# A change to a kernel

A Trainium2 kernel in Tile. Each change is traced through the code before it is run; then its result is given, and at the end why.

## The inputs

From the reference program:

~~~python
D_MODEL = 1024
BATCH = 1
SEQ = 1024
DEPTH = 1
MIX_WIDTH = D_MODEL
FOX_WIDTH = MIX_WIDTH // 2
FOX_HEAD_DIM = 64
FOX_HEADS = FOX_WIDTH // FOX_HEAD_DIM
GLA_WIDTH = MIX_WIDTH - FOX_WIDTH
GLA_HEADS = 4
GLA_VAL_DIM = GLA_WIDTH // GLA_HEADS
GLA_KEY_DIM = GLA_VAL_DIM // 2
GLA_KEY_WIDTH = GLA_HEADS * GLA_KEY_DIM
GLA_GATE_RANK = 16
GLA_GATE_TEMP = 16.0
GLA_CHUNK = 64
Q_BLOCK = 128
D_FF = ((8 * D_MODEL // 3 + 255) // 256) * 256
LN_EPS = 1e-5
RMS_EPS = 1e-6
N_MOD = 6
DEEPNORM_ALPHA = (2.0 * DEPTH) ** 0.25
DEEPNORM_BETA = (8.0 * DEPTH) ** -0.25
IN_SPLITS = [
    FOX_WIDTH,
    FOX_WIDTH,
    FOX_WIDTH,
    FOX_HEADS,
    GLA_KEY_WIDTH,
    GLA_KEY_WIDTH,
    GLA_WIDTH,
    GLA_GATE_RANK,
    GLA_WIDTH,
]
IN_WIDTH = sum(IN_SPLITS)
kernel_name = "hymba_fox_gla_deepnorm_adaln_layer"
_drawn_inputs = setup_inputs
def setup_inputs(seed: int = 0) -> dict:
    key = jax.random.key(seed)
    ks = jax.random.split(key, 17)
    f32 = jnp.float32
    nrm = lambda k, shape, s: (jax.random.normal(k, shape, f32) * s)
    return {
        "x": nrm(ks[0], (BATCH, SEQ, D_MODEL), 1.0),
        "c": nrm(ks[1], (BATCH, D_MODEL), 1.0),
        "w_c": nrm(ks[2], (D_MODEL, N_MOD * D_MODEL), 0.3 * D_MODEL ** -0.5),
        "b_c": nrm(ks[3], (N_MOD * D_MODEL,), 0.02),
        "w_in": nrm(ks[4], (D_MODEL, IN_WIDTH), D_MODEL ** -0.5),
        "b_f": nrm(ks[5], (FOX_HEADS,), 0.1),
        "w_a2": nrm(ks[6], (GLA_GATE_RANK, GLA_KEY_WIDTH), GLA_GATE_RANK ** -0.5),
        "b_a": nrm(ks[7], (GLA_KEY_WIDTH,), 0.1),
        "g_gla": 1.0 + nrm(ks[8], (GLA_WIDTH,), 0.02),
        "w_o": nrm(ks[9], (MIX_WIDTH, D_MODEL), DEEPNORM_BETA * MIX_WIDTH ** -0.5),
        "ln1_g": 1.0 + nrm(ks[10], (D_MODEL,), 0.02),
        "ln1_b": nrm(ks[11], (D_MODEL,), 0.02),
        "w_gate": nrm(ks[12], (D_MODEL, D_FF), D_MODEL ** -0.5),
        "w_up": nrm(ks[13], (D_MODEL, D_FF), D_MODEL ** -0.5),
        "w_down": nrm(ks[14], (D_FF, D_MODEL), DEEPNORM_BETA * D_FF ** -0.5),
        "ln2_g": 1.0 + nrm(ks[15], (D_MODEL,), 0.02),
        "ln2_b": nrm(ks[16], (D_MODEL,), 0.02),
    }
def setup_inputs(seed=0):
    import zlib
    import numpy as np
    out = dict(_drawn_inputs(seed))
    spreads = {}
    factors = {'b_f': 27.486,
     'b_a': 4.432,
     'g_gla': 21.652,
     'ln1_g': 2.77,
     'ln1_b': 2.673,
     'ln2_g': 23.059,
     'ln2_b': 23.18}
    for name, (base, spread) in spreads.items():
        noise = np.random.default_rng([zlib.crc32(name.encode()), seed]).standard_normal(out[name].shape)
        drawn = base * np.exp(spread * noise) if base else spread * noise
        out[name] = jnp.asarray(drawn.astype(out[name].dtype))
    for name, factor in factors.items():
        out[name] = (out[name] * factor).astype(out[name].dtype)
    return out
~~~

## The kernel

This version passes the check below. Parts that the changes do not touch are left out, as marked.

~~~python
from contextlib import ExitStack
import concourse.bass as bass
import concourse.tile as tile
from concourse import bass_utils, mybir
from concourse.masks import make_identity
from concourse._compat import with_exitstack
F32 = mybir.dt.float32
F32R = mybir.dt.float32r
U8 = mybir.dt.uint8
I32 = mybir.dt.int32
AF = mybir.ActivationFunctionType
ALU = mybir.AluOpType
P = 128
D = 1024
S = 1024
NK = D // P
NT = S // P
FOX_H = 8
GLA_H = 4
GATE_TEMP = 16.0
D_FF = 2816
NF = D_FF // P
LN_EPS = 1e-5
RMS_EPS = 1e-6
ALPHA = 2.0 ** 0.25
C_FQ, C_FK, C_FV, C_FF = 0, 512, 1024, 1536
C_GQ, C_GK, C_GV, C_GA, C_GR = 1544, 1800, 2056, 2568, 2584
# ... lines 28 to 51 left out
):
    nc = tc.nc
    xr = x[0]
    outr = out[0]
    cp = ctx.enter_context(tc.tile_pool(name="consts", bufs=1))
    wp = ctx.enter_context(tc.tile_pool(name="weights", bufs=3))
    sp = ctx.enter_context(tc.tile_pool(name="slots", bufs=1))
    mp = ctx.enter_context(tc.tile_pool(name="small", bufs=2))
    pp = ctx.enter_context(tc.tile_pool(name="psum", bufs=1, space=bass.MemoryType.PSUM))
    dp = ctx.enter_context(tc.tile_pool(name="scratch", bufs=1, space=bass.MemoryType.DRAM))
    uid = [0]
    def nm(s):
        uid[0] += 1
        return f"{s}_{uid[0]}"
    def slot(i, shape=(1024,), dt=F32, name="t"):
        return sp.tile([P, *shape], dt, tag=f"s{i}", name=nm(name))
    def bank(tag, name="ps"):
        return pp.tile([P, 512], F32, tag=tag, name=nm(name))
    def wide(tag, name="pw"):
        return pp.tile([P, 1024], F32, tag=tag, name=nm(name))
    def wtile(kind, shape, dt):
        return wp.tile([P, *shape], dt, tag=kind, name=nm(kind))
    def split(dst_hi, dst_lo, src):
        nc.scalar.copy(dst_hi, src)
        nc.vector.tensor_tensor(dst_lo, src, dst_hi.bitcast(F32), op=ALU.subtract)
    def load_split(shape, src):
        raw = wtile("raw", shape, F32)
        nc.sync.dma_start(raw, src)
        hi = wtile("hi", shape, F32R)
        lo = wtile("lo", shape, F32R)
        split(hi, lo, raw)
        return hi, lo
    def mm3(ps, lh, ll, rh, rl, start, stop):
        nc.tensor.matmul(ps, lh, rh, start=start, stop=False)
        nc.tensor.matmul(ps, lh, rl, start=False, stop=False)
        nc.tensor.matmul(ps, ll, rh, start=False, stop=stop)
    def dump(name, ap):
        if dbg is not None and name in dbg:
            nc.sync.dma_start(dbg[name], ap)
    ident = cp.tile([P, P], F32, name="ident")
    make_identity(nc, ident)
    ones = cp.tile([P, P], F32, name="ones")
    nc.vector.memset(ones, 1.0)
    half_neg = cp.tile([P, 4], F32, name="half_neg")
    nc.vector.memset(half_neg, -0.5)
    vrows = cp.tile([64, P], F32, name="vrows")
    nc.vector.memset(vrows, 0.0)
    nc.sync.dma_start(vrows[48:56, :], c.rearrange("o (k p) -> (o k) p", p=P))
    nc.sync.dma_start(vrows[0:48, :], b_c.rearrange("(m p) -> m p", p=P))
    nc.sync.dma_start(vrows[56:58, :], b_a.rearrange("(m p) -> m p", p=P))
    vps = wide("w1", "vps")
    nc.tensor.transpose(vps[:, 0:64], vrows, ident[0:64, 0:64])
    cols = cp.tile([P, 64], F32, name="cols")
    nc.vector.tensor_copy(cols, vps[:, 0:64])
    mcol = cp.tile([P, 4, 8], F32, name="mcol")
    cmask_f = mp.tile([P, P], F32, tag="mh", name="cmask_f", bufs=1)
    nc.gpsimd.affine_select(
        cmask_f, ones, pattern=[[1, P]], compare_op=ALU.is_ge, fill=0.0, base=0, channel_multiplier=-1
    )
    cmask = cp.tile([P, P], U8, name="cmask")
    nc.vector.tensor_copy(cmask, cmask_f)
    wc_v = w_c.rearrange("(k p) (m n) -> p k m n", p=P, n=D)
    uh, ul = [], []
    sacc = [bank(f"b{i}", "sacc") for i in range(4)]
    w0 = wide("w0", "sacc")
    sacc += [w0[:, 0:512], w0[:, 512:1024]]
    for j in range(NK):
        js = slice(j * P, (j + 1) * P)
        wc = []
        for g in range(2):
# ... lines 122 to 127 left out
        wh, wl = load_split((384,), w_in[js, C_GQ : C_GQ + 384])
        acc = mp.tile([P, 2 * P], F32, tag="m1", name=nm("macc"))
# ... lines 130 to 147 left out
        uf = slot(29 + j % 2, name="uf")
# ... lines 149 to 151 left out
        hi = slot(2 * j, dt=F32R, name="uh")
# ... lines 153 to 161 left out
    gq = [slot(16, name="gq"), slot(17, name="gq")]
    gk = [slot(18, name="gk"), slot(19, name="gk")]
    for m in range(3):
        dst = [gq[0], gq[1], gk[0]][m]
        for h in range(2):
            hs = slice(h * 512, (h + 1) * 512)
            if m < 2:
                nc.scalar.mul(dst[:, hs], sacc[2 * m + h], 0.125)
            else:
                nc.scalar.copy(dst[:, hs], sacc[2 * m + h])
    if stop == "mod":
        for i in range(8):
            dump(f"uh{i}", uh[i].bitcast(F32)); dump(f"ul{i}", ul[i].bitcast(F32))
        dump("gq0", gq[0]); dump("gq1", gq[1]); dump("gk0", gk[0])
        return
    pb = [0]
    def pbank(n=4, first=0):
        pb[0] += 1
        return bank(f"b{first + pb[0] % n}", "acc")
    def proj_feat(col, dst, scale, nb):
        wv = w_in[:, col : col + P].rearrange("(k p) n -> p k n", p=P)
        wh, wl = load_split((NK, P), wv)
        for h in range(2):
            hs = slice(h * 512, (h + 1) * 512)
            ps = pbank(nb)
            for k in range(NK):
                mm3(ps, wh[:, k, :], wl[:, k, :], uh[k][:, hs], ul[k][:, hs], k == 0, k == NK - 1)
            if scale == 1.0:
                nc.scalar.copy(dst[:, hs], ps)
            else:
                nc.scalar.mul(dst[:, hs], ps, scale)
    def proj_tok(col, n, nb, evac):
        ws = []
        for g in range(2):
            wv = w_in[g * 512 : (g + 1) * 512, col : col + n].rearrange("(k p) n -> p k n", p=P)
            ws.append(load_split((4, n), wv))
        for t in range(NT):
            ts = slice(t * P, (t + 1) * P)
            ps = pbank(nb)
            for k in range(NK):
                wh, wl = ws[k // 4]
                nc.tensor.matmul(ps[:, 0:n], uh[k][:, ts], wh[:, k % 4, :], start=k == 0, stop=False)
                nc.tensor.matmul(ps[:, 0:n], uh[k][:, ts], wl[:, k % 4, :], start=False, stop=False)
                nc.tensor.matmul(ps[:, 0:n], ul[k][:, ts], wh[:, k % 4, :], start=False, stop=k == NK - 1)
            evac(t, ps)
    grow_d = dp.tile([2, D], F32, name="grow_d")
    def mod_rest(m):
        acc = slot(28 + (m - 2), name="wacc")
        for k in range(NK):
            raw = wtile("raw", (D,), F32)
            nc.sync.dma_start(raw, w_c[k * P : (k + 1) * P, m * D : (m + 1) * D])
            if k == 0:
                nc.vector.tensor_scalar(acc, raw, cols[:, 48:49], None, op0=ALU.mult)
            else:
                nc.vector.scalar_tensor_tensor(
                    acc, raw, cols[:, 48 + k : 49 + k], acc, op0=ALU.mult, op1=ALU.add
                )
        ps = wide("w1", "mps")
        if m in (3, 4):
            for j in range(NK):
                nc.tensor.matmul(ps[:, j : j + 1], acc[:, j * P : (j + 1) * P], ones[:, 0:1], start=True, stop=True)
            bias = cols[:, 8 * m : 8 * m + 8]
            if m == 3:
                nc.vector.tensor_tensor(mcol[:, 2, :], ps[:, 0:8], bias, op=ALU.add)
            else:
                nc.vector.scalar_tensor_tensor(mcol[:, 3, :], ps[:, 0:8], 1.0, bias, op0=ALU.add, op1=ALU.add)
        else:
            row = slot(32, name="grow")
            brow = slot(33, name="brow")
            nc.sync.dma_start(brow[0:1, :], b_c[m * D : (m + 1) * D].rearrange("(o n) -> o n", o=1))
            for h in range(2):
                hs = slice(h * 512, (h + 1) * 512)
                nc.tensor.matmul(ps[0:1, hs], ones[:, 0:1], acc[:, hs], start=True, stop=True)
            nc.vector.scalar_tensor_tensor(row[0:1, :], ps[0:1, :], 1.0, brow[0:1, :], op0=ALU.add, op1=ALU.add)
            i = 0 if m == 2 else 1
            nc.sync.dma_start(grow_d[i : i + 1, :], row[0:1, :])
    proj_feat(C_GK + 128, gk[1], 1.0, 4)
    gv = [slot(20 + i, (2, 512), name="gv") for i in range(4)]
    ga_tok = cp.tile([P, NT, 16], F32, name="ga_tok")
    def gv_t(t):
        return gv[t // 2][:, t % 2, :]
    def evac_gv0(t, ps):
        nc.scalar.copy(gv_t(t)[:, 0:264], ps[:, 0:264])
    def evac_gv1(t, ps):
        nc.scalar.copy(gv_t(t)[:, 264:512], ps[:, 0:248])
        nc.scalar.copy(ga_tok[:, t, :], ps[:, 248:264])
# ... lines 248 to 254 left out
    def gr_t(t):
        return gr[t // 2][:, t % 2, :]
    def evac_gr(h):
        def f(t, ps):
            nc.scalar.activation(gr_t(t)[:, h * 256 : (h + 1) * 256], ps[:, 0:256], AF.Silu)
            if h == 1:
                nc.gpsimd.tensor_tensor(gr_t(t), gr_t(t), ggb, op=ALU.mult)
        return f
# ... lines 263 to 265 left out
    mod_rest(5)
    def log_sigmoid(ps, bias, t0, t1, t2, n=P):
        nc.vector.tensor_scalar(t0[0:n], ps[0:n], bias, 0.0, op0=ALU.add, op1=ALU.min)
        nc.scalar.activation(t1[0:n], ps[0:n], AF.Abs, bias=bias, scale=1.0)
        nc.scalar.activation(t1[0:n], t1[0:n], AF.Exp, scale=-1.0)
        nc.vector.tensor_scalar(t2[0:n], t1[0:n], 1.0, None, op0=ALU.add)
        nc.vector.scalar_tensor_tensor(t1[0:n], t2[0:n], 1.0, t1[0:n], op0=ALU.subtract, op1=ALU.subtract)
        nc.scalar.activation(t2[0:n], t2[0:n], AF.Ln)
        nc.vector.tensor_tensor(t0[0:n], t0[0:n], t2[0:n], op=ALU.subtract)
        nc.vector.tensor_tensor(t0[0:n], t0[0:n], t1[0:n], op=ALU.add)
    wa2 = cp.tile([16, 256], F32, name="wa2")
    nc.sync.dma_start(wa2, w_a2)
    rmask = cp.tile([P, S], F32, tag="c4b", name="rmask")
    nc.gpsimd.memset(rmask, 1.0)
    nc.gpsimd.memset(rmask.rearrange("p (n t) -> p n t", t=64)[:, :, 0:1], 0.0)
    gbuf = cp.tile([P, 1024], F32, tag="c4a", name="gbuf")
# ... lines 282 to 284 left out
    ssq = cp.tile([P, 2, NT, 2], F32, name="ssq")
    rms = cp.tile([P, 2, NT, 2], F32, name="rms")
    dec = cp.tile([P, 2, 16], F32, name="dec")
    dec12 = cp.tile([P, 2, 8], F32, name="dec12")
# ... lines 289 to 292 left out
    nc.scalar.copy(gaT[0:16, :], gps[0:16, :])
    def ch(t, i):
        return t.rearrange("p (n c t) -> p n c t", c=2, t=64)[:, :, i, :]
    gtmp = []
    for p in range(2):
        t0, t1, t2 = [slot(28 + (0, 3)[p] + i, name="gt") for i in range(3)] if p == 0 else [
            slot(31, name="gt"), slot(32, name="gt"), None]
        gtmp.append([t0, t1, t2])
    def gla_prep(p):
        aps = wide("w0", "aps")
        for h in range(2):
            hs = slice(h * 512, (h + 1) * 512)
            nc.tensor.matmul(aps[:, hs], wa2[:, p * P : (p + 1) * P], gaT[0:16, hs], start=True, stop=True)
        t0, t1, t2 = gtmp[p]
        if t2 is None:
            t2 = slot(33, name="gt")
            gtmp[p][2] = t2
        log_sigmoid(aps, cols[:, 56 + p : 57 + p], t0, t1, t2)
        nc.vector.tensor_tensor_scan(t1, rmask, t0, 0.0, op0=ALU.mult, op1=ALU.add)
        bl = t1.rearrange("p (n t) -> p n t", t=64)[:, :, 63:64]
        nc.scalar.activation(t0, t1, AF.Exp, scale=1.0 / GATE_TEMP)
        nc.vector.tensor_tensor(gq[p], gq[p], t0, op=ALU.mult)
        nc.scalar.activation(t2, t1, AF.Exp, scale=-1.0 / GATE_TEMP)
        nc.vector.tensor_tensor(t2, gk[p], t2, op=ALU.mult)
        nc.scalar.activation(dec[:, p, :], bl.rearrange("p n t -> p (n t)"), AF.Exp, scale=1.0 / GATE_TEMP)
        nc.vector.tensor_tensor(
            t0.rearrange("p (n t) -> p n t", t=64),
            bl.broadcast_to([P, 16, 64]),
            t1.rearrange("p (n t) -> p n t", t=64),
            op=ALU.subtract,
        )
        nc.scalar.activation(t0, t0, AF.Exp, scale=1.0 / GATE_TEMP)
        nc.vector.tensor_tensor(gk[p], gk[p], t0, op=ALU.mult)
        d2 = dec[:, p, :].rearrange("p (n c) -> p n c", c=2)
        nc.vector.tensor_tensor(dec12[:, p, :], d2[:, :, 0], d2[:, :, 1], op=ALU.mult)
        nc.vector.tensor_copy(ch(t1, 0), ch(gk[p], 0))
        nc.vector.tensor_copy(ch(t1, 1), ch(t2, 1))
        nc.vector.tensor_tensor(
            ch(gk[p], 0), ch(gk[p], 0), d2[:, :, 1:2].broadcast_to([P, 8, 64]), op=ALU.mult
        )
        nc.vector.tensor_copy(ch(t0, 0), ch(gq[p], 0))
        nc.vector.tensor_tensor(
            ch(t0, 1), ch(gq[p], 1), d2[:, :, 0:1].broadcast_to([P, 8, 64]), op=ALU.mult
        )
    def gla_pair(p, n):
        q2, k3, ki = gtmp[p]
        ns = slice(n * P, (n + 1) * P)
        at = wide("w0", "at")
        for h in range(2):
            r = slice(64 * h, 64 * h + 64)
            for half, kk in ((0, ki), (1, k3)):
                nc.tensor.matmul(
                    at[:, 512 * h + 64 * half : 512 * h + 64 * half + 64],
                    kk[r, ns],
                    gq[p][r, n * P + 64 * half : n * P + 64 * half + 64],
                    start=True,
                    stop=True,
                )
            nc.vector.copy_predicated(am[n % 2][h], cmask, at[:, 512 * h : 512 * h + P])
        o = bank("b2", "o")
        if n > 0:
            nc.tensor.matmul(o[:, 0:256], q2[:, ns], st[p], start=True, stop=False)
        for h in range(2):
            vs = gv_t(n)[:, (2 * p + h) * P : (2 * p + h + 1) * P]
            nc.tensor.matmul(o[:, h * P : (h + 1) * P], am[n % 2][h], vs, start=(n == 0), stop=(n == 0 or h == 1))
        if n < NT - 1:
            kt = wide("w1", "kt")
            nc.tensor.transpose(kt[:, 0:P], gk[p][:, ns], ident)
            kts = mp.tile([P, P], F32, tag="kts", name=nm("kts"))
            nc.scalar.copy(kts, kt[:, 0:P])
            kv = bank("b3", "kv")
            nc.tensor.matmul(kv[:, 0:256], kts, gv_t(n)[:, 2 * p * P : (2 * p + 2) * P], start=True, stop=True)
            for h in range(2):
                r = slice(64 * h, 64 * h + 64)
                cs = slice(h * P, (h + 1) * P)
                nc.vector.scalar_tensor_tensor(
                    st[p][r, cs], st[p][r, cs], dec12[r, p, n : n + 1], kv[r, cs], op0=ALU.mult, op1=ALU.add
                )
        osb = mp.tile([P, 256], F32, tag="m1", name=nm("osb"))
        nc.scalar.copy(osb, o[:, 0:256])
        sq = mp.tile([P, P], F32, tag="mh", name=nm("sq"), bufs=1)
        for h in range(2):
            nc.scalar.activation(sq, o[:, h * P : (h + 1) * P], AF.Square, accum_out=ssq[:, p, n, h : h + 1])
        nc.vector.tensor_scalar(
            ssq[:, p, n, :], ssq[:, p, n, :], 1.0 / P, RMS_EPS, op0=ALU.mult, op1=ALU.add
        )
        nc.gpsimd.tensor_tensor(rms[:, p, n, :], ssq[:, p, n, :], half_neg[:, 0:2], op=ALU.pow)
        for h in range(2):
            g = gr_t(n)[:, (2 * p + h) * P : (2 * p + h + 1) * P]
            nc.vector.scalar_tensor_tensor(
                g, osb[:, h * P : (h + 1) * P], rms[:, p, n, h : h + 1], g, op0=ALU.mult, op1=ALU.mult
            )
    fqk = {}
    FQ_SLOT = {0: (34, 35), 1: (36, 37), 2: (28, 29), 3: (30, 31)}
    def proj_qk(hp):
        q = slot(FQ_SLOT[hp][0], name="fq")
        k = slot(FQ_SLOT[hp][1], name="fk")
        proj_feat(C_FQ + hp * P, q, 0.125, 2)
        proj_feat(C_FK + hp * P, k, 1.0, 2)
        fqk[hp] = (q, k)
    for p in range(2):
        gla_prep(p)
    for n in range(NT):
        for p in range(2):
            gla_pair(p, n)
    proj_qk(0)
    proj_qk(1)
    proj_qk(2)
    proj_qk(3)
    if stop == "gla":
        for i in range(4):
            dump(f"og{i}", gr[i])
            dump(f"fq{i}", fqk[i][0]); dump(f"fk{i}", fqk[i][1])
        return
    vst = [slot(16 + t, (FOX_H, 2, 64), dt=F32R, name="vst") for t in range(NT)]
    ff_tok = cp.tile([P, NT, 8], F32, name="ff_tok")
    def evac_fv(g):
        def f(t, ps):
            src = ps[:, 0:256].rearrange("p (h d) -> p h d", d=64)
            hi = vst[t][:, 4 * g : 4 * g + 4, 0, :]
            lo = vst[t][:, 4 * g : 4 * g + 4, 1, :]
            nc.scalar.copy(hi, src)
            nc.vector.tensor_tensor(lo, src, hi.bitcast(F32), op=ALU.subtract)
            if g == 1:
                nc.scalar.copy(ff_tok[:, t, :], ps[:, 256:264])
        return f
    proj_tok(C_FV, 256, 2, evac_fv(0))
    proj_tok(C_FV + 256, 264, 2, evac_fv(1))
    bf = cp.tile([8, 1], F32, name="bf")
# ... lines 422 to 425 left out
    f0, f1, f2 = slot(32, name="f0"), slot(33, name="f1"), cp.tile([P, S], F32, tag="c4b", name="f2")
    log_sigmoid(fps, bf, f0, f1, f2, n=8)
# ... lines 428 to 430 left out
    nd = cp.tile([40, S], F32R, tag="c4a", name="nd")
    nc.scalar.copy(nd[0:8], f1[0:8])
    nc.vector.tensor_tensor(nd[32:40], f1[0:8], nd[0:8].bitcast(F32), op=ALU.subtract)
    smask = cp.tile([P, S], F32, tag="c4b", name="smask")
# ... lines 435 to 448 left out
    yp_d = dp.tile([S, D], F32, name="yp_d")
# ... lines 450 to 461 left out
        ts = slice(t * P, (t + 1) * P)
        ps = bank("b3", "yg")
# ... lines 464 to 468 left out
        yt = wtile("raw", (512,), F32)
# ... lines 470 to 472 left out
    for par in range(2):
        a1, a2, b1, b2 = [slot(8 + 4 * par + i, dt=F32R, name="stk") for i in range(4)]
        z = 64 - 64 * par
        nc.gpsimd.memset(a2[z : z + 64].bitcast(F32), 0.0)
        nc.gpsimd.memset(b2[z : z + 64].bitcast(F32), 0.0)
        nc.gpsimd.memset(a2[z : z + 2].bitcast(F32), 1.0)
        nc.gpsimd.memset(b2[z : z + 4].bitcast(F32), -1.0)
        stk.append((a1, a2, b1, b2))
    def fox_stack(h):
        par = h % 2
        fq, fk = fqk[h // 2]
        a1, a2, b1, b2 = stk[par]
        r = slice(64 * par, 64 * par + 64)
        o = slice(64 - 64 * par, 128 - 64 * par)
        z = 64 - 64 * par
        nc.gpsimd.tensor_scalar(a1[r], fq[r], 1.0, 1.0, op0=ALU.mult, op1=ALU.mult)
        nc.gpsimd.tensor_scalar(b1[r], fk[r], 1.0, 1.0, op0=ALU.mult, op1=ALU.mult)
        nc.vector.tensor_tensor(a1[o], fq[r], a1[r].bitcast(F32), op=ALU.subtract)
        nc.vector.tensor_tensor(b2[r], fk[r], b1[r].bitcast(F32), op=ALU.subtract)
        nc.sync.dma_start(a2[r].bitcast(F32), a1[r].bitcast(F32))
        nc.sync.dma_start(b1[o].bitcast(F32), b1[r].bitcast(F32))
        for i in range(2):
            nc.sync.dma_start(a2[z + 2 + i : z + 3 + i].bitcast(F32), nd[32 * i + h : 32 * i + h + 1].bitcast(F32))
            nc.sync.dma_start(b2[z + i : z + i + 1].bitcast(F32), nd[32 * i + h : 32 * i + h + 1].bitcast(F32))
    PSLOT = (32, 33, 34, 35)
    pcount = [0]
    tcount = [0]
    def fox_pair(h, i, of):
        a1, a2, b1, b2 = stk[h % 2]
        n = (2 * i + 2) * P
        ps_ = []
        for j in range(2):
            qb = 2 * i + j
            qs = slice(qb * P, (qb + 1) * P)
            nk = (qb + 1) * P
            sc = wide(f"w{qb % 2}", "sc")
# ... lines 509 to 514 left out
            sm = mp.tile([P, 4], F32, tag="sm", name=nm("sm"), bufs=6)
# ... lines 516 to 551 left out
        tmp = mp.tile([P, 256], F32, tag="m1", name=nm("pvt"))
        nc.scalar.copy(tmp[r, :], pv[o, 0:256])
        nc.vector.tensor_tensor(of[r, i * 256 : (i + 1) * 256], pv[r, 0:256], tmp[r, :], op=ALU.add)
    ofh, ofl = [], []
# ... lines 556 to 558 left out
    for h in range(FOX_H):
        hp = h // 2
# ... lines 561 to 566 left out
        if h % 2 == 1:
            OS = {0: (36, 37), 1: (28, 29), 2: (30, 31), 3: (24, 25)}[hp]
# ... lines 569 to 575 left out
    if stop == "fox":
        for i in range(4):
            dump(f"oh{i}", ofh[i].bitcast(F32)); dump(f"ol{i}", ofl[i].bitcast(F32))
            dump(f"gh{i}", ogh[i].bitcast(F32)); dump(f"gl{i}", ogl[i].bitcast(F32))
        for i in range(8):
            t = slot(8 + i)
            nc.sync.dma_start(t, yp_d[i * P : (i + 1) * P, :])
            dump(f"yg{i}", t)
        return
    tc2 = [0]
    def tmp512(name):
        tc2[0] += 1
        return cp.tile([P, 512], F32, tag=("c4a", "c4b")[tc2[0] % 2], name=nm(name))
    def bcast(i, v, name):
        t = slot(i, name=name)
        nc.sync.dma_start(t, v.partition_broadcast(P))
        return t
    def layer_norm(r, g, b):
        bs = mp.tile([P, 2, 6], F32, tag="bs", name=nm("bs"), bufs=3)
        for h in range(2):
            nc.vector.bn_stats(bs[:, h, :], r[:, h * 512 : (h + 1) * 512])
        mv = mp.tile([P, 4], F32, tag="mv", name=nm("mv"), bufs=3)
        nc.vector.bn_aggr(mv[:, 0:2], bs)
        nc.vector.tensor_scalar(mv[:, 1:2], mv[:, 1:2], LN_EPS, None, op0=ALU.add)
        nc.gpsimd.tensor_tensor(mv[:, 2:3], mv[:, 1:2], half_neg[:, 0:1], op=ALU.pow)
        nc.vector.scalar_tensor_tensor(r, r, mv[:, 0:1], g, op0=ALU.subtract, op1=ALU.mult)
        nc.vector.scalar_tensor_tensor(r, r, mv[:, 2:3], b, op0=ALU.mult, op1=ALU.add)
    gm = bcast(8, grow_d[0, :], "gm")
    l1g = bcast(9, ln1_g, "l1g")
    l1b = bcast(10, ln1_b, "l1b")
    x1_d = dp.tile([S // 2, D], F32, name="x1_d")
    x1s = {}
    def woproj_fox(wf, h, t, r, yp):
        ts = slice(t * P, (t + 1) * P)
        hs = slice(h * 512, (h + 1) * 512)
        ps = bank(f"b{t % 2 + 2}", "yo")
        for k in range(4):
            wh, wl = wf[k // 2]
            nc.tensor.matmul(ps, ofh[k][:, ts], wh[:, k % 2, :], start=k == 0, stop=False)
            nc.tensor.matmul(ps, ofh[k][:, ts], wl[:, k % 2, :], start=False, stop=False)
            nc.tensor.matmul(ps, ofl[k][:, ts], wh[:, k % 2, :], start=False, stop=k == 3)
        nc.vector.tensor_tensor(yp[:, hs], ps, yp[:, hs], op=ALU.add)
        nc.gpsimd.tensor_tensor(yp[:, hs], yp[:, hs], gm[:, hs], op=ALU.mult)
        nc.vector.scalar_tensor_tensor(r[:, hs], r[:, hs], ALPHA, yp[:, hs], op0=ALU.mult, op1=ALU.add)
    def mixer_out(half):
        rt, yt = [], []
        for q in range(4):
            t = 4 * half + q
            r = slot(11 + q + 4 * half, name="r")
            nc.sync.dma_start(r, xr[t * P : (t + 1) * P, :])
            rt.append(r)
            y = slot((0, 1, 2, 3, 4, 5, 6, 7)[q + 4 * half], name="yp")
            nc.sync.dma_start(y, yp_d[t * P : (t + 1) * P, :])
            yt.append(y)
        for h in range(2):
            wf = [
                load_split(
                    (2, 512),
                    w_o[g * 256 : (g + 1) * 256, h * 512 : (h + 1) * 512].rearrange("(k p) n -> p k n", p=P),
                )
                for g in range(2)
            ]
            for q in range(4):
                woproj_fox(wf, h, 4 * half + q, rt[q], yt[q])
        for q in range(4):
            t = 4 * half + q
            layer_norm(rt[q], l1g, l1b)
            if half == 1:
                nc.sync.dma_start(x1_d[q * P : (q + 1) * P, :], rt[q])
        return rt
    U2 = (32, 33, 34, 35, 19, 20, 21, 22)
    def make_u2(half, rt):
        us = []
        for k2 in range(4):
            hi = slot(U2[2 * k2], (2, 512), dt=F32R, name="u2h")
            lo = slot(U2[2 * k2 + 1], (2, 512), dt=F32R, name="u2l")
            for a in range(2):
                k = 2 * k2 + a
                ps = bank(f"b{a}", "u2p")
                for q in range(4):
                    nc.tensor.transpose(ps[:, q * P : (q + 1) * P], rt[q][:, k * P : (k + 1) * P], ident)
                uf = tmp512("uf")
                nc.scalar.activation(
                    uf, ps, AF.Identity, bias=mcol[:, 2, k : k + 1], scale=mcol[:, 3, k : k + 1]
                )
                split(hi[:, a, :], lo[:, a, :], uf)
                us.append((hi[:, a, :], lo[:, a, :]))
        return us
    HT = (0, 1, 2, 3, 4, 5, 6, 7, 23, 24, 25, 26, 27, 28, 29, 30, 31, 36, 37, 8, 9, 10)
    fc = [0]
    def ffn_up(us):
        ht = []
        for f2 in range(NF // 2):
            hh = slot(HT[2 * f2], (2, 512), dt=F32R, name="hh")
            hl = slot(HT[2 * f2 + 1], (2, 512), dt=F32R, name="hl")
            for a in range(2):
                f = 2 * f2 + a
                fs = slice(f * P, (f + 1) * P)
                ps = wide(f"w{fc[0] % 2}", "gu")
                fc[0] += 1
                for m, w in enumerate((w_gate, w_up)):
                    wh, wl = load_split((NK, P), w[:, fs].rearrange("(k p) n -> p k n", p=P))
                    for k in range(NK):
                        mm3(
                            ps[:, m * 512 : (m + 1) * 512], wh[:, k, :], wl[:, k, :], us[k][0], us[k][1],
                            k == 0, k == NK - 1,
                        )
                sg = tmp512("sg")
                nc.scalar.activation(sg, ps[:, 0:512], AF.Silu)
                nc.vector.tensor_tensor(sg, ps[:, 512:1024], sg, op=ALU.mult)
                split(hh[:, a, :], hl[:, a, :], sg)
                ht.append((hh[:, a, :], hl[:, a, :]))
        return ht
    def ffn_down(half, ht, rt, gf, l2g, l2b):
        if rt is None:
            rt = []
            for q in range(4):
                r = slot(11 + q, name="r2")
                nc.sync.dma_start(r, x1_d[q * P : (q + 1) * P, :])
                rt.append(r)
        for h in range(2):
            hs = slice(h * 512, (h + 1) * 512)
            ps = [bank(f"b{q}", "dn") for q in range(4)]
            for f2 in range(NF // 2):
                wh, wl = load_split(
                    (2, 512), w_down[f2 * 256 : (f2 + 1) * 256, hs].rearrange("(k p) n -> p k n", p=P)
                )
                for a in range(2):
                    f = 2 * f2 + a
                    for q in range(4):
                        qs = slice(q * P, (q + 1) * P)
                        hh, hl = ht[f]
                        st_, sp_ = f == 0, f == NF - 1
                        nc.tensor.matmul(ps[q], hh[:, qs], wh[:, a, :], start=st_, stop=False)
                        nc.tensor.matmul(ps[q], hh[:, qs], wl[:, a, :], start=False, stop=False)
                        nc.tensor.matmul(ps[q], hl[:, qs], wh[:, a, :], start=False, stop=sp_)
            for q in range(4):
                tmp = tmp512("tmp")
                nc.vector.tensor_tensor(tmp, ps[q], gf[:, hs], op=ALU.mult)
                nc.vector.scalar_tensor_tensor(
                    rt[q][:, hs], rt[q][:, hs], ALPHA, tmp, op0=ALU.mult, op1=ALU.add
                )
        for q in range(4):
            t = 4 * half + q
            layer_norm(rt[q], l2g, l2b)
            nc.sync.dma_start(outr[t * P : (t + 1) * P, :], rt[q])
    xa = mixer_out(0)
    ua = make_u2(0, xa)
    xb = mixer_out(1)
    ha = ffn_up(ua)
    ub = make_u2(1, xb)
    gf = bcast(15, grow_d[1, :], "gf")
    l2g = bcast(16, ln2_g, "l2g")
    l2b = bcast(17, ln2_b, "l2b")
    ffn_down(0, ha, xa, gf, l2g, l2b)
    hb = ffn_up(ub)
    ffn_down(1, hb, None, gf, l2g, l2b)
_INS = ['x', 'c', 'w_c', 'b_c', 'w_in', 'b_f', 'w_a2', 'b_a', 'g_gla', 'w_o', 'ln1_g', 'ln1_b', 'w_gate', 'w_up',
        'w_down', 'ln2_g', 'ln2_b']
_OUTS = [((1, 1024, 1024), 'float32')]
def kernel(**inputs):
# ... lines 737 to 740 left out
    from concourse.bass_utils import run_bass_kernel_spmd as _run
    nc = _bacc.Bacc("TRN2", target_bir_lowering=False, num_devices=1)
    arrays, args = {}, []
    for name in _INS:
        a = _np.ascontiguousarray(inputs[name])
        arrays[f"in_{name}_dram"] = a
        args.append(nc.dram_tensor(f"in_{name}_dram", a.shape, _mybir.dt.from_np(a.dtype), kind="ExternalInput").ap())
    for i, (shape, dtype) in enumerate(_OUTS):
        dt = _mybir.dt.from_np(_np.dtype(dtype))
        args.append(nc.dram_tensor(f"out_{i}_dram", shape, dt, kind="ExternalOutput").ap())
# ... lines 751 to 756 left out
~~~

## The check

Each version is built for the chip and then run in the instruction-level simulator with its race detector on. The run must end, and the outputs must be finite and agree with the reference within bounds. A version can fail by a data race, a semaphore race, a deadlock, NaN or inf, wrong values, a read of memory that it has not written, or a refusal by the build. The simulator fills memory that was never written with NaN and refuses most reads of bytes that still belong to an earlier tile. Tile gives a tile its slot at its first write; tiles of one tag take their slots in the order in which the code first writes them, while other ready work may be reordered; a deadlock over slots is found when the kernel is built.

## Change 1, to the kernel above

~~~diff
--- before.py
+++ after.py
@@ -94,16 +94,19 @@
     nc.vector.memset(ones, 1.0)
     half_neg = cp.tile([P, 4], F32, name="half_neg")
     nc.vector.memset(half_neg, -0.5)
-    vrows = cp.tile([64, P], F32, name="vrows")
+    vrows = cp.tile([96, P], F32, name="vrows")
     nc.vector.memset(vrows, 0.0)
     nc.sync.dma_start(vrows[48:56, :], c.rearrange("o (k p) -> (o k) p", p=P))
     nc.sync.dma_start(vrows[0:48, :], b_c.rearrange("(m p) -> m p", p=P))
     nc.sync.dma_start(vrows[56:58, :], b_a.rearrange("(m p) -> m p", p=P))
+    nc.sync.dma_start(vrows[64:72, :], ln1_g.rearrange("(m p) -> m p", p=P))
+    nc.sync.dma_start(vrows[72:80, :], ln1_b.rearrange("(m p) -> m p", p=P))
     vps = wide("w1", "vps")
-    nc.tensor.transpose(vps[:, 0:64], vrows, ident[0:64, 0:64])
-    cols = cp.tile([P, 64], F32, name="cols")
-    nc.vector.tensor_copy(cols, vps[:, 0:64])
+    nc.tensor.transpose(vps[:, 0:96], vrows, ident[0:96, 0:96])
+    cols = cp.tile([P, 96], F32, name="cols")
+    nc.vector.tensor_copy(cols, vps[:, 0:96])
     mcol = cp.tile([P, 4, 8], F32, name="mcol")
+    bcol = cp.tile([P, 8], F32, name="bcol")
     cmask_f = mp.tile([P, P], F32, tag="mh", name="cmask_f", bufs=1)
     nc.gpsimd.affine_select(
         cmask_f, ones, pattern=[[1, P]], compare_op=ALU.is_ge, fill=0.0, base=0, channel_multiplier=-1
@@ -178,18 +181,21 @@
     def pbank(n=4, first=0):
         pb[0] += 1
         return bank(f"b{first + pb[0] % n}", "acc")
+    def load_feat(col):
+        return load_split((NK, P), w_in[:, col : col + P].rearrange("(k p) n -> p k n", p=P))
+    def proj_half(w, dst, h, scale, nb):
+        hs = slice(h * 512, (h + 1) * 512)
+        ps = pbank(nb)
+        for k in range(NK):
+            mm3(ps, w[0][:, k, :], w[1][:, k, :], uh[k][:, hs], ul[k][:, hs], k == 0, k == NK - 1)
+        if scale == 1.0:
+            nc.scalar.copy(dst[:, hs], ps)
+        else:
+            nc.scalar.mul(dst[:, hs], ps, scale)
     def proj_feat(col, dst, scale, nb):
-        wv = w_in[:, col : col + P].rearrange("(k p) n -> p k n", p=P)
-        wh, wl = load_split((NK, P), wv)
-        for h in range(2):
-            hs = slice(h * 512, (h + 1) * 512)
-            ps = pbank(nb)
-            for k in range(NK):
-                mm3(ps, wh[:, k, :], wl[:, k, :], uh[k][:, hs], ul[k][:, hs], k == 0, k == NK - 1)
-            if scale == 1.0:
-                nc.scalar.copy(dst[:, hs], ps)
-            else:
-                nc.scalar.mul(dst[:, hs], ps, scale)
+        w = load_feat(col)
+        for h in range(2):
+            proj_half(w, dst, h, scale, nb)
     def proj_tok(col, n, nb, evac):
         ws = []
         for g in range(2):
@@ -225,6 +231,9 @@
                 nc.vector.tensor_tensor(mcol[:, 2, :], ps[:, 0:8], bias, op=ALU.add)
             else:
                 nc.vector.scalar_tensor_tensor(mcol[:, 3, :], ps[:, 0:8], 1.0, bias, op0=ALU.add, op1=ALU.add)
+                nc.vector.tensor_tensor(bcol, cols[:, 72:80], mcol[:, 3, :], op=ALU.mult)
+                nc.vector.tensor_tensor(mcol[:, 2, :], mcol[:, 2, :], bcol, op=ALU.add)
+                nc.vector.tensor_tensor(mcol[:, 3, :], mcol[:, 3, :], cols[:, 64:72], op=ALU.mult)
         else:
             row = slot(32, name="grow")
             brow = slot(33, name="brow")
@@ -325,13 +334,13 @@
         nc.vector.tensor_tensor(gk[p], gk[p], t0, op=ALU.mult)
         d2 = dec[:, p, :].rearrange("p (n c) -> p n c", c=2)
         nc.vector.tensor_tensor(dec12[:, p, :], d2[:, :, 0], d2[:, :, 1], op=ALU.mult)
-        nc.vector.tensor_copy(ch(t1, 0), ch(gk[p], 0))
-        nc.vector.tensor_copy(ch(t1, 1), ch(t2, 1))
-        nc.vector.tensor_tensor(
+        nc.gpsimd.tensor_scalar(ch(t1, 0), ch(gk[p], 0), 1.0, 1.0, op0=ALU.mult, op1=ALU.mult)
+        nc.gpsimd.tensor_scalar(ch(t1, 1), ch(t2, 1), 1.0, 1.0, op0=ALU.mult, op1=ALU.mult)
+        nc.gpsimd.tensor_tensor(
             ch(gk[p], 0), ch(gk[p], 0), d2[:, :, 1:2].broadcast_to([P, 8, 64]), op=ALU.mult
         )
-        nc.vector.tensor_copy(ch(t0, 0), ch(gq[p], 0))
-        nc.vector.tensor_tensor(
+        nc.gpsimd.tensor_scalar(ch(t0, 0), ch(gq[p], 0), 1.0, 1.0, op0=ALU.mult, op1=ALU.mult)
+        nc.gpsimd.tensor_tensor(
             ch(t0, 1), ch(gq[p], 1), d2[:, :, 0:1].broadcast_to([P, 8, 64]), op=ALU.mult
         )
     def gla_pair(p, n):
@@ -384,21 +393,33 @@
             )
     fqk = {}
     FQ_SLOT = {0: (34, 35), 1: (36, 37), 2: (28, 29), 3: (30, 31)}
-    def proj_qk(hp):
+    def qk_units(hp):
         q = slot(FQ_SLOT[hp][0], name="fq")
         k = slot(FQ_SLOT[hp][1], name="fk")
-        proj_feat(C_FQ + hp * P, q, 0.125, 2)
-        proj_feat(C_FK + hp * P, k, 1.0, 2)
         fqk[hp] = (q, k)
-    for p in range(2):
-        gla_prep(p)
+        us = []
+        for col, dst, scale in ((C_FQ + hp * P, q, 0.125), (C_FK + hp * P, k, 1.0)):
+            w = []
+            for h in range(2):
+                def f(w=w, col=col, dst=dst, scale=scale, h=h):
+                    if not w:
+                        w.append(load_feat(col))
+                    proj_half(w[0], dst, h, scale, 2)
+                us.append(f)
+        return us
+    units = qk_units(0) + qk_units(1)
+    gla_prep(0)
+    units.pop(0)()
+    gla_prep(1)
+    units.pop(0)()
     for n in range(NT):
         for p in range(2):
             gla_pair(p, n)
-    proj_qk(0)
-    proj_qk(1)
-    proj_qk(2)
-    proj_qk(3)
+        if units:
+            units.pop(0)()
+    for hp in (2, 3):
+        for f in qk_units(hp):
+            f()
     if stop == "gla":
         for i in range(4):
             dump(f"og{i}", gr[i])
@@ -487,8 +508,8 @@
         z = 64 - 64 * par
         nc.gpsimd.tensor_scalar(a1[r], fq[r], 1.0, 1.0, op0=ALU.mult, op1=ALU.mult)
         nc.gpsimd.tensor_scalar(b1[r], fk[r], 1.0, 1.0, op0=ALU.mult, op1=ALU.mult)
-        nc.vector.tensor_tensor(a1[o], fq[r], a1[r].bitcast(F32), op=ALU.subtract)
-        nc.vector.tensor_tensor(b2[r], fk[r], b1[r].bitcast(F32), op=ALU.subtract)
+        nc.gpsimd.tensor_tensor(a1[o], fq[r], a1[r].bitcast(F32), op=ALU.subtract)
+        nc.gpsimd.tensor_tensor(b2[r], fk[r], b1[r].bitcast(F32), op=ALU.subtract)
         nc.sync.dma_start(a2[r].bitcast(F32), a1[r].bitcast(F32))
         nc.sync.dma_start(b1[o].bitcast(F32), b1[r].bitcast(F32))
         for i in range(2):
@@ -590,60 +611,65 @@
         t = slot(i, name=name)
         nc.sync.dma_start(t, v.partition_broadcast(P))
         return t
-    def layer_norm(r, g, b):
-        bs = mp.tile([P, 2, 6], F32, tag="bs", name=nm("bs"), bufs=3)
-        for h in range(2):
-            nc.vector.bn_stats(bs[:, h, :], r[:, h * 512 : (h + 1) * 512])
-        mv = mp.tile([P, 4], F32, tag="mv", name=nm("mv"), bufs=3)
+    def ln_stats(r, half, bs):
+        nc.vector.bn_stats(bs[:, half, :], r[:, half * 512 : (half + 1) * 512])
+    def ln_scale(bs):
+        mv = mp.tile([P, 4], F32, tag="mv", name=nm("mv"), bufs=4)
         nc.vector.bn_aggr(mv[:, 0:2], bs)
         nc.vector.tensor_scalar(mv[:, 1:2], mv[:, 1:2], LN_EPS, None, op0=ALU.add)
         nc.gpsimd.tensor_tensor(mv[:, 2:3], mv[:, 1:2], half_neg[:, 0:1], op=ALU.pow)
-        nc.vector.scalar_tensor_tensor(r, r, mv[:, 0:1], g, op0=ALU.subtract, op1=ALU.mult)
-        nc.vector.scalar_tensor_tensor(r, r, mv[:, 2:3], b, op0=ALU.mult, op1=ALU.add)
-    gm = bcast(8, grow_d[0, :], "gm")
-    l1g = bcast(9, ln1_g, "l1g")
-    l1b = bcast(10, ln1_b, "l1b")
+        return mv
+    def new_bs():
+        return mp.tile([P, 2, 6], F32, tag="bs", name=nm("bs"), bufs=4)
     x1_d = dp.tile([S // 2, D], F32, name="x1_d")
-    x1s = {}
-    def woproj_fox(wf, h, t, r, yp):
-        ts = slice(t * P, (t + 1) * P)
-        hs = slice(h * 512, (h + 1) * 512)
-        ps = bank(f"b{t % 2 + 2}", "yo")
-        for k in range(4):
-            wh, wl = wf[k // 2]
-            nc.tensor.matmul(ps, ofh[k][:, ts], wh[:, k % 2, :], start=k == 0, stop=False)
-            nc.tensor.matmul(ps, ofh[k][:, ts], wl[:, k % 2, :], start=False, stop=False)
-            nc.tensor.matmul(ps, ofl[k][:, ts], wh[:, k % 2, :], start=False, stop=k == 3)
-        nc.vector.tensor_tensor(yp[:, hs], ps, yp[:, hs], op=ALU.add)
-        nc.gpsimd.tensor_tensor(yp[:, hs], yp[:, hs], gm[:, hs], op=ALU.mult)
-        nc.vector.scalar_tensor_tensor(r[:, hs], r[:, hs], ALPHA, yp[:, hs], op0=ALU.mult, op1=ALU.add)
-    def mixer_out(half):
+    XS = ((8, 9, 10, 11), (4, 5, 6, 7))
+    YS = ((0, 1, 2, 3), (16, 17, 18, 19))
+    def mixer_loads(half):
         rt, yt = [], []
         for q in range(4):
             t = 4 * half + q
-            r = slot(11 + q + 4 * half, name="r")
+            r = slot(XS[half][q], name="r")
             nc.sync.dma_start(r, xr[t * P : (t + 1) * P, :])
             rt.append(r)
-            y = slot((0, 1, 2, 3, 4, 5, 6, 7)[q + 4 * half], name="yp")
+            y = slot(YS[half][q], name="yp")
             nc.sync.dma_start(y, yp_d[t * P : (t + 1) * P, :])
             yt.append(y)
-        for h in range(2):
+        return rt, yt
+    def mixer_out(half, rt, yt):
+        bs = [new_bs() for q in range(4)]
+        for h in range(2):
+            hs = slice(h * 512, (h + 1) * 512)
             wf = [
-                load_split(
-                    (2, 512),
-                    w_o[g * 256 : (g + 1) * 256, h * 512 : (h + 1) * 512].rearrange("(k p) n -> p k n", p=P),
-                )
+                load_split((2, 512), w_o[g * 256 : (g + 1) * 256, hs].rearrange("(k p) n -> p k n", p=P))
                 for g in range(2)
             ]
             for q in range(4):
-                woproj_fox(wf, h, 4 * half + q, rt[q], yt[q])
+                t = 4 * half + q
+                ts = slice(t * P, (t + 1) * P)
+                r, yp = rt[q], yt[q]
+                ps = bank(f"b{q % 2 + 2}", "yo")
+                for k in range(4):
+                    wh, wl = wf[k // 2]
+                    nc.tensor.matmul(ps, ofh[k][:, ts], wh[:, k % 2, :], start=k == 0, stop=False)
+                    nc.tensor.matmul(ps, ofh[k][:, ts], wl[:, k % 2, :], start=False, stop=False)
+                    nc.tensor.matmul(ps, ofl[k][:, ts], wh[:, k % 2, :], start=False, stop=k == 3)
+                nc.vector.tensor_tensor(yp[:, hs], ps, yp[:, hs], op=ALU.add)
+                nc.gpsimd.tensor_tensor(yp[:, hs], yp[:, hs], gm[:, hs], op=ALU.mult)
+                nc.vector.scalar_tensor_tensor(r[:, hs], r[:, hs], ALPHA, yp[:, hs], op0=ALU.mult, op1=ALU.add)
+                ln_stats(r, h, bs[q])
+                if h == 1:
+                    mv = ln_scale(bs[q])
+                    nc.vector.scalar_tensor_tensor(
+                        mv[:, 3:4], mv[:, 0:1], -1.0, mv[:, 2:3], op0=ALU.mult, op1=ALU.mult
+                    )
+                    nc.scalar.activation(r, r, AF.Identity, bias=mv[:, 3:4], scale=mv[:, 2:3])
+    def mixer_affine(half, rt):
         for q in range(4):
-            t = 4 * half + q
-            layer_norm(rt[q], l1g, l1b)
+            nc.gpsimd.tensor_tensor(rt[q], rt[q], l1g, op=ALU.mult)
+            nc.gpsimd.tensor_tensor(rt[q], rt[q], l1b, op=ALU.add)
             if half == 1:
                 nc.sync.dma_start(x1_d[q * P : (q + 1) * P, :], rt[q])
-        return rt
-    U2 = (32, 33, 34, 35, 19, 20, 21, 22)
+    U2 = (32, 33, 34, 35, 20, 21, 22, 23)
     def make_u2(half, rt):
         us = []
         for k2 in range(4):
@@ -661,10 +687,11 @@
                 split(hi[:, a, :], lo[:, a, :], uf)
                 us.append((hi[:, a, :], lo[:, a, :]))
         return us
-    HT = (0, 1, 2, 3, 4, 5, 6, 7, 23, 24, 25, 26, 27, 28, 29, 30, 31, 36, 37, 8, 9, 10)
+    HT = (0, 1, 2, 3, 26, 27, 15, 12, 16, 17, 18, 19, 24, 25, 28, 29, 30, 31, 36, 37, 13, 14)
     fc = [0]
-    def ffn_up(us):
+    def ffn_up(us, between=()):
         ht = []
+        between = list(between)
         for f2 in range(NF // 2):
             hh = slot(HT[2 * f2], (2, 512), dt=F32R, name="hh")
             hl = slot(HT[2 * f2 + 1], (2, 512), dt=F32R, name="hl")
@@ -685,51 +712,90 @@
                 nc.vector.tensor_tensor(sg, ps[:, 512:1024], sg, op=ALU.mult)
                 split(hh[:, a, :], hl[:, a, :], sg)
                 ht.append((hh[:, a, :], hl[:, a, :]))
+            if between:
+                between.pop(0)()
         return ht
-    def ffn_down(half, ht, rt, gf, l2g, l2b):
-        if rt is None:
-            rt = []
-            for q in range(4):
-                r = slot(11 + q, name="r2")
-                nc.sync.dma_start(r, x1_d[q * P : (q + 1) * P, :])
-                rt.append(r)
+    def ffn_down(half, ht, rt, last):
+        bs = [new_bs() for q in range(4)]
         for h in range(2):
             hs = slice(h * 512, (h + 1) * 512)
-            ps = [bank(f"b{q}", "dn") for q in range(4)]
-            for f2 in range(NF // 2):
-                wh, wl = load_split(
-                    (2, 512), w_down[f2 * 256 : (f2 + 1) * 256, hs].rearrange("(k p) n -> p k n", p=P)
-                )
-                for a in range(2):
-                    f = 2 * f2 + a
-                    for q in range(4):
-                        qs = slice(q * P, (q + 1) * P)
-                        hh, hl = ht[f]
-                        st_, sp_ = f == 0, f == NF - 1
-                        nc.tensor.matmul(ps[q], hh[:, qs], wh[:, a, :], start=st_, stop=False)
-                        nc.tensor.matmul(ps[q], hh[:, qs], wl[:, a, :], start=False, stop=False)
-                        nc.tensor.matmul(ps[q], hl[:, qs], wh[:, a, :], start=False, stop=sp_)
-            for q in range(4):
+            if h == 0:
+                wide_ps = [wide(f"w{i}", "dn") for i in range(2)]
+                ps = [wide_ps[q // 2][:, (q % 2) * 512 : (q % 2 + 1) * 512] for q in range(4)]
+            else:
+                ps = [bank(f"b{q}", "dn") for q in range(4)]
+            def mms(f, q, wh, wl):
+                qs = slice(q * P, (q + 1) * P)
+                hh, hl = ht[f]
+                nc.tensor.matmul(ps[q], hh[:, qs], wh, start=f == 0, stop=False)
+                nc.tensor.matmul(ps[q], hh[:, qs], wl, start=False, stop=False)
+                nc.tensor.matmul(ps[q], hl[:, qs], wh, start=False, stop=f == NF - 1)
+            def evac(q):
                 tmp = tmp512("tmp")
                 nc.vector.tensor_tensor(tmp, ps[q], gf[:, hs], op=ALU.mult)
                 nc.vector.scalar_tensor_tensor(
                     rt[q][:, hs], rt[q][:, hs], ALPHA, tmp, op0=ALU.mult, op1=ALU.add
                 )
-        for q in range(4):
-            t = 4 * half + q
-            layer_norm(rt[q], l2g, l2b)
-            nc.sync.dma_start(outr[t * P : (t + 1) * P, :], rt[q])
-    xa = mixer_out(0)
+                if last:
+                    ln_stats(rt[q], h, bs[q])
+            nkeep = 4 if last and h == 1 else 0
+            for f2 in range(NF // 2 - nkeep):
+                wh, wl = load_split(
+                    (2, 512), w_down[f2 * 256 : (f2 + 1) * 256, hs].rearrange("(k p) n -> p k n", p=P)
+                )
+                for a in range(2):
+                    for q in range(4):
+                        mms(2 * f2 + a, q, wh[:, a, :], wl[:, a, :])
+            kept = []
+            for i in range(nkeep):
+                f2 = NF // 2 - nkeep + i
+                raw = wtile("raw", (2, 512), F32)
+                nc.sync.dma_start(raw, w_down[f2 * 256 : (f2 + 1) * 256, hs].rearrange("(k p) n -> p k n", p=P))
+                wh = slot(U2[2 * i], (2, 512), dt=F32R, name="wdh")
+                wl = slot(U2[2 * i + 1], (2, 512), dt=F32R, name="wdl")
+                split(wh, wl, raw)
+                kept.append((f2, wh, wl))
+            for q in range(4):
+                for f2, wh, wl in kept:
+                    for a in range(2):
+                        mms(2 * f2 + a, q, wh[:, a, :], wl[:, a, :])
+                evac(q)
+                if last and h == 1:
+                    out_norm(half, q, rt[q], bs[q])
+    def out_norm(half, q, r, bs=None):
+        if bs is None:
+            bs = new_bs()
+            for h in range(2):
+                ln_stats(r, h, bs)
+        mv = ln_scale(bs)
+        t = 4 * half + q
+        nc.vector.scalar_tensor_tensor(r, r, mv[:, 0:1], l2g, op0=ALU.subtract, op1=ALU.mult)
+        for h in range(2):
+            hs = slice(h * 512, (h + 1) * 512)
+            nc.vector.scalar_tensor_tensor(r[:, hs], r[:, hs], mv[:, 2:3], l2b[:, hs], op0=ALU.mult, op1=ALU.add)
+            nc.sync.dma_start(outr[t * P : (t + 1) * P, hs], r[:, hs])
+    xa, ya = mixer_loads(0)
+    gm = bcast(12, grow_d[0, :], "gm")
+    xb, yb = mixer_loads(1)
+    mixer_out(0, xa, ya)
     ua = make_u2(0, xa)
-    xb = mixer_out(1)
-    ha = ffn_up(ua)
+    mixer_out(1, xb, yb)
+    l1g = bcast(13, ln1_g, "l1g")
+    l1b = bcast(14, ln1_b, "l1b")
+    ha = ffn_up(ua, [lambda: None, lambda: mixer_affine(0, xa)])
     ub = make_u2(1, xb)
-    gf = bcast(15, grow_d[1, :], "gf")
-    l2g = bcast(16, ln2_g, "l2g")
-    l2b = bcast(17, ln2_b, "l2b")
-    ffn_down(0, ha, xa, gf, l2g, l2b)
-    hb = ffn_up(ub)
-    ffn_down(1, hb, None, gf, l2g, l2b)
+    mixer_affine(1, xb)
+    gf = bcast(4, grow_d[1, :], "gf")
+    l2g = bcast(5, ln2_g, "l2g")
+    l2b = bcast(6, ln2_b, "l2b")
+    ffn_down(0, ha, xa, False)
+    hb = ffn_up(ub, [(lambda: None), (lambda: None)] + [(lambda q=q: out_norm(0, q, xa[q])) for q in range(4)])
+    xc = []
+    for q in range(4):
+        r = slot(8 + q, name="r2")
+        nc.sync.dma_start(r, x1_d[q * P : (q + 1) * P, :])
+        xc.append(r)
+    ffn_down(1, hb, xc, True)
 _INS = ['x', 'c', 'w_c', 'b_c', 'w_in', 'b_f', 'w_a2', 'b_a', 'g_gla', 'w_o', 'ln1_g', 'ln1_b', 'w_gate', 'w_up',
         'w_down', 'ln2_g', 'ln2_b']
 _OUTS = [((1, 1024, 1024), 'float32')]
~~~

### Trace

**1. The hunks in order.**
- `vrows` goes from 64 to 96 rows, with ln1_g in rows 64–71 and ln1_b in 72–79. `cols` gets 96 columns and `bcol` is new; the transpose lands in tag `w1`.
- `proj_feat` is split into `load_feat` and `proj_half`.
- `mod_rest(4)` folds ln1_g and ln1_b into `mcol`.
- The tail of `gla_prep` moves to gpsimd.
- `proj_qk` becomes eight closures placed among the GLA pairs (banks b0, b1; slots 34–37).
- Two subtractions in `fox_stack` move to gpsimd.
- `layer_norm` is split up. Slots become XS 8–11 and 4–7, YS 0–3 and 16–19, gm 12, l1g 13, l1b 14.
- `U2` and `HT` get new slot lists, and `ffn_up` takes `between`.
- `ffn_down` uses w0/w1 for h=0 and b0–b3 for h=1, and gains `kept` and `out_norm`. The final call order is new.

**2. Columns.** Does `cols[:, 64:72]` hold ln1_g by feature? Row 64+m holds elements m·128 to m·128+127, so after the transpose column 64+k, partition p is g[128k+p]. That is the layout of `mcol[:, 3, k]`. `memset(vrows, 0.0)` covers all 96 rows, so rows 58–63 and 80–95 are written. 96 output columns are 384 bytes, inside one bank. Closed.

**3. The fold.** Wanted is (x̂·g+b)·s+shift = x̂·(g·s)+(b·s+shift). The code forms `bcol` = b·s, adds it to `mcol[:, 2, :]`, and only then multiplies `mcol[:, 3, :]` by g. It needs `mod_rest(3)` to come before `mod_rest(4)`. Those calls are in left-out lines, so this is not judged.

**4. GLA tail on gpsimd.** Every operand (`gk[p]`, `t0`, `t1`, `t2`, `dec`, `gq[p]`) is in SBUF, so the Trainium skill's rule that GpSimd cannot reach PSUM is kept. `ch(t1, 0)` is copied from `ch(gk[p], 0)` before the in-place multiply, and partitions are aligned throughout. Dependence tracking carries the order.

**5. QK units.** `units` holds 4+4 closures: two are popped around the preps and six at n=0..5, so the list ends at n=5. Unit 0 loads weights in `w` and unit 1 reuses them; between the two, `gla_prep(1)` takes no raw/hi/lo tile. `proj_half(..., 2)` uses b0 and b1, while `gla_pair` uses b2, b3, w0 and w1. Pairs 2 and 3 write slots 28–31 only after the last `gla_pair` in code order. No clash.

**6. `fox_stack`.** `nc.gpsimd.tensor_tensor(a1[o], fq[r], a1[r].bitcast(F32), ...)` reads partitions 0–63 and writes 64–127 when par=0. The Trainium skill says each core works on its own 16 partitions for an ordinary tensor_tensor, but does not state whether the build refuses a shifted output. This stays a possible refusal. The F32R output dtype on gpsimd already occurs in `nc.gpsimd.tensor_scalar(a1[r], ...)`.

**7. Mixer slots.** x: 8–11 (half 0) and 4–7 (half 1); y: 0–3 and 16–19; gm 12. All these tags had their earlier uses before, in code order, as far as the lines print. Each bs tile is written at h=0 and h=1 and read by `ln_scale` at h=1, with four buffers for four tiles. The activation gives r·rstd − mean·rstd, which is x̂. `make_u2(0, xa)` reads x̂ before `mixer_affine(0, xa)` alters it, since that call is `between` entry 1, after f2=1 of `ffn_up(ua)`. Sound.

**8. `HT` in `ffn_up(ua)`.** The pairs by f2 are 0:(0,1), 1:(2,3), 2:(26,27), 3:(15,12), 4:(16,17), 5:(18,19), 6:(24,25), 7:(28,29), 8:(30,31), 9:(36,37), 10:(13,14). Slot 12 (gm) is last read in `mixer_out(1)`, earlier in the code; 16–19 (yb) likewise. Do 13 and 14 have finished tenants at f2=10? They hold `l1g = bcast(13, ...)` and `l1b = bcast(14, ...)`.

**9. Readers of l1g and l1b.** `mixer_affine(0, xa)` runs inside `ffn_up(ua)` after f2=1. The second reader is `mixer_affine(1, xb)`, and the code reads:
`ha = ffn_up(ua, ...)`, `ub = make_u2(1, xb)`, `mixer_affine(1, xb)`.
So a read of l1g comes after the code's first write of the tile that takes slot 13. With `bufs=1`, that tile waits until l1g is released, and the release depends on all accessors of l1g, the later one included.

**10. Can other work be reordered to break the wait?** `mixer_affine(1, xb)` writes `rt[q]` in place, so it must follow every transpose in `make_u2(1, xb)` that reads xb. Those go k=0 to b0, k=1 to b1, and k=2 to b0 again. The k=2 tile needs the k=0 bank released, which needs `nc.scalar.activation(uf, ps, ...)` with `uf = tmp512("uf")`.

`tmp512` alternates c4a and c4b, one buffer each. The last two tiles before it are the `sg` of f=20 and the `sg` of f=21, one in each tag. Tiles of one tag are first written in code order, so the first `uf` waits for `sg` of f=20 to be released. That `sg` is read by `split(hh[:, a, :], hl[:, a, :], sg)`, whose destinations are slots 13 and 14.

**11. The cycle.** hh at f2=10 waits for l1g's release; that waits for `mixer_affine(1, xb)`; that waits for the transposes of k=2..7; those wait for the k=0 and k=1 `uf` writes; those wait for the `sg` tiles of f=20 and f=21; those wait for the split into hh and hl at f2=10. Each link is a single-buffer tag or a write after a read, and no choice of ready work removes one. In the earlier version l1g sat in slot 9, and both halves' layer norms came before `ffn_up(ua)`, so this order is new.

**12. Remaining places.** gf, l2g and l2b take 4–6 after xb's last use. `out_norm(0, q, ...)` runs at f2=2..5 of `hb`, before `r2` reuses 8–11. `kept` uses the eight U2 slots once each, after ub's last read. `ffn_down` at h=0 uses w0 and w1 halves, one bank per group, so two accumulating groups never share a bank. The sums match over f=0..21 in both branches. Nothing further found. SBUF growth is about 256 bytes per partition, and the total cannot be formed from the printed lines.

**13. Weighing.** The slot cycle of step 11 holds on every schedule and should be found when the kernel is built. The shifted gpsimd output of step 6 is only a possible refusal. The forecast is a deadlock over slots 13 and 14.

Verdict before the run: it deadlocks (chance of passing: 4 in 100).

### Result

The version deadlocked.

~~~text
DeadlockException: Deadlock detected!
Tile gf_1241_7484 (needed by I-7485, InstDMACopy from kernel.py::612) is waiting for a slot of tag 's4' of pool 'slots' (bufs=1); all of that tag's slots are held by r_929_5434.
Tile l2g_1242_7486 (needed by I-7487, InstDMACopy from kernel.py::612) is waiting for a slot of tag 's5' of pool 'slots' (bufs=1); all of that tag's slots are held by r_931_5438.
Tile l2b_1243_7488 (needed by I-7489, InstDMACopy from kernel.py::612) is waiting for a slot of tag 's6' of pool 'slots' (bufs=1); all of that tag's slots are held by r_933_5442.
Tile hh_1199_7258 (needed by I-7324, InstTensorCopy from kernel.py::75) is waiting for a slot of tag 's13' of pool 'slots' (bufs=1); all of that tag's slots are held by l1g_1017_5906.
Tile u2p_1225_7414 (needed by I-7415, InstMatmult from kernel.py::682) is waiting for a slot of tag 'b0' of pool 'psum' (bufs=1); all of that tag's slots are held by u2p_1219_7394.
Tile u2p_1227_7423 (needed by I-7424, InstMatmult from kernel.py::682) is waiting for a slot of tag 'b1' of pool 'psum' (bufs=1); all of that tag's slots are held by u2p_1221_7403.
Tile uf_1220_7399 (needed by I-7400, InstActivation from kernel.py::684) is waiting for a slot of tag 'c4b' of pool 'consts' (bufs=1); all of that tag's slots are held by sg_1208_7321.
Tile uf_1222_7408 (needed by I-7409, InstActivation from kernel.py::684) is waiting for a slot of tag 'c4a' of pool 'consts' (bufs=1); all of that tag's slots are held by sg_1216_7387.
Tile hi_1298_7904 (needed by I-7906, InstTensorCopy from kernel.py::75) is waiting for a slot of tag 'hi' of pool 'weights' (bufs=3); all of that tag's slots are held by hi_1281_7798, hi_1292_7844, hi_1295_7874.
Tile raw_1306_7992 (needed by I-7993, InstDMACopy from kernel.py::79) is waiting for a slot of tag 'raw' of pool 'weights' (bufs=3); all of that tag's slots are held by raw_1297_7902, raw_1300_7932, raw_1303_7962.
[cut]
~~~

## Trying a fix

Step 11 found this cycle: hh_1199 waits on s13 held by l1g_1017, u2p_1225 on b0 held by u2p_1219, uf_1220 on c4b held by sg_1208. All 38 slots are occupied, so the second affine needs its gains reloaded into c4a and c4b.

~~~diff
--- before.py
+++ after.py
@@ -785,4 +785,8 @@
     ha = ffn_up(ua, [lambda: None, lambda: mixer_affine(0, xa)])
     ub = make_u2(1, xb)
+    l1g = cp.tile([P, D], F32, tag="c4a", name=nm("l1g"))
+    nc.sync.dma_start(l1g, ln1_g.partition_broadcast(P))
+    l1b = cp.tile([P, D], F32, tag="c4b", name=nm("l1b"))
+    nc.sync.dma_start(l1b, ln1_b.partition_broadcast(P))
     mixer_affine(1, xb)
     gf = bcast(4, grow_d[1, :], "gf")
~~~

The tiles in slots 13 and 14 now have only the first affine as reader, which needs nothing later than f2=1. The reloads follow the last uf tiles and precede the first tmp of ffn_down. Both tags already hold 1024 floats in gbuf and rmask, so no space is added. Remaining risks are the left-out order of mod_rest(3) and mod_rest(4), the shifted gpsimd subtraction, and four bs tiles that stay unwritten; all seem modest. Chance of passing: 83 in 100.

The patched version passed the check.

The patched version passed, so the cycle is gone and no second fault hid behind it in the check; it was not run on a chip. The patch cures the fault and keeps the change whole. It costs two more broadcast loads, and the first `tmp` tiles of `ffn_down(0)` now wait for `mixer_affine(1, xb)` to release c4a and c4b. Of the risks forecast, none failed the check.

## Why change 1 failed

The deciding rule is the one stated under the check: a tile takes its slot at first write, in code order within a tag. With `bufs=1` it also waits for the last reader of the earlier tile, even one written further down. Before the change, `l1g` and `l1b` had their last readers in `mixer_out(1)`, before `ffn_up(ua)` took slots 9 and 10 again.

On a chip. The build stops while the instructions are being ordered, so no program exists and nothing reaches a chip.

The trace in hindsight. Steps 8 to 11 decided it, and they hold: the message prints the waits on s13, b0, b1, c4a and c4b. The links between them, such as the read of `l1g` in `mixer_affine(1, xb)`, are read from the code.

Step 3 left the order of `mod_rest(3)` and `mod_rest(4)` open because those calls are left out. The patched version keeps the fold and its outputs agree with the reference, which supports that order: the other one would have read an unwritten `mcol[:, 2, :]`. Step 6's possible refusal of the shifted gpsimd output is settled for the check: the patched version leaves those lines as they are and passes.

To carry over. When a single-buffer constant's slot is reused by a later loop and one of its readers moves after that loop, check whether that reader must wait, for instance through PSUM banks or scratch tags, for work that needs the loop's tile in that slot.
